# A change to a kernel

A Trainium2 kernel in raw Bass. Each change is traced through the code before it is run; then its result is given, and at the end why.

## The inputs

From the reference program:

~~~python
D_MODEL = 1024
BATCH = 1
SEQ = 256
DEPTH = 1
DEC_BATCH = 8
DEC_SEQ = 8
PAST_LEN = 1024
PAGE_SIZE = 128
HEAD_DIM = 64
MIX_WIDTH = D_MODEL
SB_WIDTH = MIX_WIDTH // 2
DIFF_WIDTH = MIX_WIDTH - SB_WIDTH
SB_HEADS = SB_WIDTH // HEAD_DIM
DIFF_HEADS = DIFF_WIDTH // (2 * HEAD_DIM)
PROJ_WIDTH = 3 * SB_WIDTH + 3 * DIFF_WIDTH
N_EXPERTS = 32
TOP_K = 4
D_FF = D_MODEL
SWIGLU_LIMIT = 7.0
SWIGLU_ALPHA = 1.702
Q_BLOCK = 128
EXPERT_BLOCK = 128
LN_EPS = 1e-5
DEEPNORM_ALPHA = (2.0 * DEPTH) ** 0.25
DEEPNORM_BETA = (8.0 * DEPTH) ** -0.25
NEG_INF = -1e30
kernel_name = "hybrid_sb_diff_moe_deepnorm_step"
~~~

The reference program's inputs, by name, type and shape:

~~~text
x_prompt: float32 [1, 256, 1024]
x_sample: float32 [8, 8, 1024]
cache_sb_k: float32 [1, 80, 128, 8, 64]
cache_sb_v: float32 [1, 80, 128, 8, 64]
cache_diff_k: float32 [1, 80, 128, 4, 2, 64]
cache_diff_v: float32 [1, 80, 128, 4, 128]
page_table: int32 [8, 8]
w_in: float32 [1, 1024, 3072]
lambda_q1: float32 [1, 64]
lambda_k1: float32 [1, 64]
lambda_q2: float32 [1, 64]
lambda_k2: float32 [1, 64]
subln_g: float32 [1, 128]
w_out: float32 [1, 1024, 1024]
ln1_g: float32 [1, 1024]
ln1_b: float32 [1, 1024]
w_router: float32 [1, 1024, 32]
b_router: float32 [1, 32]
w_gate_up: float32 [1, 32, 1024, 2048]
b_gate_up: float32 [1, 32, 2048]
w_down: float32 [1, 32, 1024, 1024]
b_down: float32 [1, 32, 1024]
ln2_g: float32 [1, 1024]
ln2_b: float32 [1, 1024]
~~~

## The kernel

This version passes the check below. Parts that the changes do not touch are left out, as marked.

~~~python
from contextlib import ExitStack
import numpy as np
import concourse.bass as bass
from concourse import mybir
ALU = mybir.AluOpType
ACT = mybir.ActivationFunctionType
AX = mybir.AxisListType
F32 = mybir.dt.float32
I32 = mybir.dt.int32
U32 = mybir.dt.uint32
P = 128
D = 1024
# ... lines 13 to 23 left out
EXPERTS, TOP_K = 32, 4
SLOTS = 64
# ... lines 26 to 28 left out
BANK = 512
# ... lines 30 to 56 left out
        at, n = CONST[name]
# ... lines 58 to 94 left out
class Count:
    def __init__(self, eng, sem):
        self.eng, self.sem, self.n, self.turn = eng, sem, 0, None
    def enter(self, turn, per, start=0):
        self.turn, self.per, self.first, self.start = turn, per, self.n, start
    def leave(self, turns):
        assert self.n - self.first == self.per, (self.sem, self.n - self.first, self.per)
        self.n = self.first + self.per * turns
        self.turn = None
    def wait(self, back=0):
# ... lines 105 to 109 left out
    def mark(self, ins, k=1):
# ... lines 111 to 113 left out
    def link(self, ins):
        self.mark(ins)
        self.wait()
def decoder_step(nc, a, out, consts):
# ... lines 118 to 120 left out
    with ExitStack() as ctx:
        arena = ctx.enter_context(nc.sbuf_tensor("arena", [P, 52800], F32))
        small_i = ctx.enter_context(nc.sbuf_tensor("small_i", [P, 288], I32))
        psum = ctx.enter_context(nc.psum_tensor("psum", [P, 8, BANK], F32))
        top = [0]
        def sem(name):
            return ctx.enter_context(nc.semaphore(name))
        def room(n, at=None):
# ... lines 129 to 242 left out
        one, neg_max, total, factor, coef, neg_lam, lam_e = (
            cols[:, 0:1], cols[:, 1:9], cols[:, 9:17], cols[:, 17:25], cols[:, 25:26], cols[:, 26:27], cols[:, 27:29])
# ... lines 245 to 263 left out
        PIECES = ((0, 0, (0, 2, 4, 6)), (0, 0, (1, 3, 5, 7)), (0, 1, (0, 2)), (0, 1, (1, 3)), (0, 1, (4, 6)), (0, 1, (5, 7)),
                  (1, 0, (0, 2, 1, 3)), (1, 0, (4, 6, 5, 7)), (1, 1, (0, 1)), (1, 1, (2, 3)), (1, 1, (4, 5)), (1, 1, (6, 7)))
        BESIDE, FIRST_DIFF = 8, 6
# ... lines 267 to 272 left out
        def piece_cols(p, t):
            first, n = (4 * (p % 2) if p < BESIDE else 2 * (p - BESIDE)), len(PIECES[p][2])
            return t[:, first:first + n]
# ... lines 276 to 281 left out
        with nc.Block() as block:
            @block.sync
            def _(sp):
# ... lines 285 to 296 left out
                def load_halves(first, end):
                    for i in range(first, end):
# ... lines 299 to 417 left out
            def _(pe):
# ... lines 419 to 449 left out
                def row(n, k, first=False):
                    i = 2 * n + k // 4
                    if first and k % 4 == 0:
# ... lines 453 to 572 left out
                def mix_values(u, pages, last=False):
# ... lines 574 to 586 left out
                    if last:
# ... lines 588 to 726 left out
            def _(act):
# ... lines 728 to 730 left out
                for n, b in enumerate((2, 0, 1)):
                    t0, nt = BLOCKS[b]
                    act.wait_ge(x_turned, n + 1)
                    nc.scalar.activation(xT[:, 0:4, t0:t0 + nt],
                                         psum[:, X_BANKS[n][0], :].rearrange("p (c t) -> p c t", c=4)[:, :, 0:nt], ACT.Copy
# ... lines 736 to 740 left out
                def copy_columns(y, pair):
                    src, ready = side_ready(y, f"columns{pair}")
                    nc.scalar.activation(qkT[:, 2 * y, 2 * pair:2 * pair + 2, :], src.rearrange("p (h t) -> p h t", h=2),
                                         ACT.Copy, scale=Q_SCALE).then_inc(ready, 1)
                def copy_key_rows(y, b):
# ... lines 746 to 748 left out
                    nc.scalar.activation(key_rows, src, ACT.Copy).then_inc(ready, 1)
                def copy_value_rows(y, b):
                    src, ready = side_ready(y, f"values{b}")
                    nc.scalar.activation(v_new[:, b, y * 512:(y + 1) * 512], src, ACT.Copy).then_inc(ready, 1)
                def copy_other_half(y, kind):
# ... lines 754 to 757 left out
                    if kind == 1:
                        ins = nc.scalar.activation(upper[64:128, :], src[0:64, :], ACT.Copy)
                    else:
                        ins = nc.scalar.activation(upper[0:64, :], src[64:128, :], ACT.Copy)
                    ins.then_inc(upper_copied, 1)
                def copy_turned_rows(y, b):
                    src, ready = side_ready(y, f"turn_rows{b}")
                    nc.scalar.activation(qkT[:, 2 * y + 1, :, b * P:(b + 1) * P], src.rearrange("p (h t) -> p h t", h=4),
                                         ACT.Copy).then_inc(ready, 1)
                def copy_turned_samples(y, kind, half):
# ... lines 768 to 770 left out
                    nc.scalar.activation(dst, src[r, :].rearrange("p (j t) -> p j t", j=8), ACT.Copy,
# ... lines 772 to 832 left out
                def copy_weights(u):
# ... lines 834 to 836 left out
                    own.mark(nc.scalar.activation(w_past[u % 2], psum[:, W_BANK, :], ACT.Copy))
                    own.wait()
                    nc.scalar.activation(w_own[u % 2][0:DEC_T, :], psum[0:DEC_T, side_of(u), OWN:OWN + 64], ACT.Copy
                                         ).then_inc(w_copied, 1)
                def rows(u):
# ... lines 842 to 847 left out
                    nc.scalar.activation(o_rows, psum[:, O_BANK, 0:P], ACT.Copy, scale=row_factor[:, 0:1] if y else 1.0
                                         ).then_inc(o_copied, 1)
                def place_queries(u):
# ... lines 851 to 855 left out
                    for i in range(4):
                        r = slice(32 * i, 32 * i + 32)
                        nc.scalar.activation(q_blocks[u % 2][r, :, 8 * i:8 * i + 8], spread[r, y, :, 8 * b:8 * b + 8],
                                             ACT.Copy).then_inc(blocks_ready, 1)
                def place_own_keys(u, h):
# ... lines 861 to 865 left out
                    nc.scalar.activation(T[96:128, 8 * h:8 * h + 8, QUARTER:KEYS_Q],
                                         own_keys[OWN_ROWS[y], 8 * h:8 * h + 8, 8 * b:8 * b + 8], ACT.Copy
# ... lines 868 to 900 left out
                def copy_piece(p):
# ... lines 902 to 905 left out
                    nc.scalar.activation(piece_turned(p)[:, 0:n], psum[:, piece_bank(p), 0:n], ACT.Copy).then_inc(p_copied, 1)
                def store_piece(p):
                    y, qb, maps = PIECES[p]
                    n, first = len(maps) // (1 + y), 4 * y + maps[0] // 2
                    r = slice(0, P) if y else slice(64 * (maps[0] % 2), 64 * (maps[0] % 2) + 64)
                    act.wait_ge(p_mixed, p + 1)
                    nc.scalar.activation(mixT[r, first:first + n, qb * P:(qb + 1) * P],
                                         psum[r, piece_bank(p), 0:n * P].rearrange("p (h q) -> p h q", q=P), ACT.Copy
# ... lines 914 to 1176 left out
        x1 = room(3 * D).rearrange("p (b d) -> p b d", b=3)
# ... lines 1178 to 1182 left out
        places = room(24).rearrange("p (j b k) -> p j b k", j=2, b=3)
        slot_token = room(TABLE_ITEMS)
        sel, slot_in = room(12).rearrange("p (b k) -> p b k", b=3), room(3)
        pick_rows = room(3 * SLOTS).rearrange("p (b s) -> p b s", b=3)
# ... lines 1187 to 1205 left out
        logits = room(EXPERTS)
        picked = room(3 * EXPERTS).rearrange("p (b e) -> p b e", b=3)
        sixties, item, at = (room(4 * EXPERTS).rearrange("p (n e) -> p n e", n=4) for _ in range(3))
        end, begin, first_item, started = (room(EXPERTS) for _ in range(4))
        hot_tmp = room(3 * TOP_K * EXPERTS).rearrange("p (j k e) -> p j k e", j=3, k=TOP_K)
        tables_at = 52800 - max(SLOT, 12 * (SLOTS + TABLE_ITEMS))
        slot_hot = room(12 * SLOTS, at=tables_at).rearrange("p (b k s) -> p b k s", b=3, k=TOP_K)
        item_hot = room(12 * TABLE_ITEMS, at=tables_at + 12 * SLOTS).rearrange("p (b k i) -> p b k i", b=3, k=TOP_K)
        started_col = room(1)
        slot_far = mixT.rearrange("p k t -> p (k t)")[:, SLOT:SLOT + 4 * SLOTS].rearrange("p (k s) -> p k s", k=TOP_K)
        assert top[0] <= tables_at
        squares, r_norm = rT.rearrange("p k t -> p (k t)")[:, 0:4 * TOKENS], rT.rearrange("p k t -> p (k t)")[:, 4 * TOKENS:]
        diffT = mixT[:, 4:8, :].rearrange("p h t -> p (h t)")
        count_i = small_i[:, 76:77]
        first_i = small_i[:, 80:112]
        started_i = small_i[:, 112:176]
        idx8 = small_i[:, 176:200].bitcast(U32).rearrange("p (b k) -> p b k", b=3)
        c_loaded = sem("c_loaded")
        ln_loaded = sem("ln_loaded")
        bias_loaded, xg_turned, xg_copied = sem("bias_loaded"), sem("xg_turned"), sem("xg_copied")
        bias_used, expert_marked = sem("bias_used"), sem("expert_marked")
        sel_done, pick_ready, fetched, xg_ready = sem("sel_done"), sem("pick_ready"), sem("fetched"), sem("xg_ready")
        order = (2, 0, 1)
        squared, marks_set, sums_done, root_ready, heads_normed = (
            sem("squared"), sem("marks_set"), sem("sums_done"), sem("root_ready"), sem("heads_normed"))
        projected = sem("projected")
        half_moved, var_ready, std_ready = sem("half_moved"), sem("var_ready"), sem("std_ready")
        r_ready, r_turned, r_copied, logits_done, rows_ready = (
            sem("r_ready"), sem("r_turned"), sem("r_copied"), sem("logits_done"), sem("rows_ready"))
        places_set, slot_done = sem("places_set"), sem("slot_done")
        router_scaled, router_summed = sem("router_scaled"), sem("router_summed")
        top_ready, logits_read, picked_ready = (
            sem("top_ready"), sem("logits_read"), sem("picked_ready"))
        ranked, table_done, col_ready, col_turned = (
            sem("ranked"), sem("table_done"), sem("col_ready"), sem("col_turned"))
        dve_link = sem("dve_link")
        routed, listed, gates_raised = sem("routed"), sem("listed"), sem("gates_raised")
        one_col = ones[:, 0:1]
        SUM_BANK = (6, 7, 2)
        PROJ_BANK = {0: 4, 1: 0}
        spare = [mixT.rearrange("p k t -> p (k t)")[:, 0:SLOT], ln_rows[:, 0:2, :].rearrange("p n d -> p (n d)")]
        def fetch_block(b, first, last):
            for h in range(2):
                ins = nc.tensor.matmul(psum[64 * h:64 * h + 64, 2, :], pick_rows[:, b, :],
                                       x1[:, b, h * 512:(h + 1) * 512], start=first, stop=last)
            return ins
        def turn_rows():
            pairs = xg.rearrange("p (j q r) -> p j r q", j=2, r=2)
            for c in range(4):
                ins = nc.tensor.transpose(psum[:, 2, c * P:(c + 1) * P], pairs[:, c // 2, c % 2, :], ident)
            ins.then_inc(xg_turned, 1)
        def add_bias():
            for h in range(2):
                for n in range(2):
                    ins = nc.tensor.matmul(psum[64 * h:64 * h + 64, n, :], expert_hot[32 * n:32 * n + 32, :],
                                           biases[32 * n:32 * n + 32, h * 512:h * 512 + 512],
                                           start=True, stop=False)
            ins.then_inc(bias_used, 1)
        def rows_of_item(dve, t):
            nc.vector.scalar_tensor_tensor(out=sel, in0=places[:, 1, :, :], scalar=const["slot"][:, bass.ds(t, 1)],
                                           in1=places[:, 0, :, :], op0=ALU.is_equal, op1=ALU.mult).then_inc(sel_done, 1)
            dve.wait_ge(sel_done, 2 * t - 1)
            nc.vector.tensor_reduce(slot_in, sel, AX.X, ALU.add).then_inc(sel_done, 1)
            dve.wait_ge(sel_done, 2 * t)
            for b in (0, 1, 2):
                nc.vector.tensor_scalar(pick_rows[:, b, :], const["slot1"][:, 0:SLOTS], slot_in[:, b:b + 1], None,
                                        ALU.is_equal).then_inc(pick_ready, 1)
        def mark_expert(number):
            return nc.vector.tensor_scalar(expert_hot[0:2 * EXPERTS, :],
                                           const["row32"][0:2 * EXPERTS, :].to_broadcast([2 * EXPERTS, SLOTS]),
                                           number, None, ALU.is_equal).then_inc(expert_marked, 1)
        top[0] = item_end
        gate_in, up_in, sig, hid, hidT, y_rows = (room(512) for _ in range(6))
        b_down, weightT = room(512), room(TOKENS)
        base = room(3 * D).rearrange("p (b d) -> p b d", b=3)
        scatter = room(TOKENS)
        item_gate = room(3 * TABLE_ITEMS).rearrange("p (b i) -> p b i", b=3)
        gate_tmp = room(TOP_K * TABLE_ITEMS).rearrange("p (k i) -> p k i", k=TOP_K)
        assert top[0] <= tables_at
        b_down_loaded, weight_ready, weight_turned, weight_copied, bias_done, base_ready = (
            sem("b_down_loaded"), sem("weight_ready"), sem("weight_turned"), sem("weight_copied"), sem("bias_done"),
            sem("base_ready"))
        hid_ready, hid_turned, hid_copied, y_copied = (
            sem("hid_ready"), sem("hid_turned"), sem("hid_copied"), sem("y_copied"))
        w_used = {s: sem(f"w_used{s}") for s in range(0, RING, 2)}
        spares_loaded = sem("spares_loaded")
        gate_clamped, sig_ready, e_dve = (
            sem("gate_clamped"), sem("sig_ready"), sem("e_dve"))
        base_set, scatter_ready, combined, drained = (
            sem("base_set"), sem("scatter_ready"), sem("combined"), sem("drained"))
        def items(eng, body, routed):
            body(0, first=True)
            eng.wait_ge(routed, 1)
            extras = eng.value_load(count_i[0:1, 0:1], min_val=0, max_val=MAX_EXTRA)
            with eng.Fori(1, EXPERTS) as t:
                body(t)
            with eng.Fori(0, GROUP) as i:
                with eng.If(i < extras):
                    body(i + EXPERTS)
            with eng.If(extras > GROUP):
                with eng.Fori(GROUP, MAX_EXTRA) as i:
                    with eng.If(i < extras):
                        body(i + EXPERTS)
            return extras
        y_out = sem("y_out")
        last_cols = room(16)
        halves, minus_mean, variance, roots = last_cols[:, 0:6], last_cols[:, 6:9], last_cols[:, 9:12], last_cols[:, 12:15]
        pair = room(P)
        ln_halves = room(D).rearrange("p (n d) -> p n d", n=2)
        off = room(D, at=top[0])
        spare.append(room(SLOT))
        assert top[0] <= tables_at
        spare.append(room(SLOT, at=tables_at))
        last_order = (0, 1, 2)
        mean_set = (4, 6, 7)
        PART = ((5, 6), (3, 4), (5, 6))
        LAST_PART = ((5, 6), (7, 2), (3, 4))
        def products_of(b, banks):
            rows, w = base_of(b)
            if banks[1] == banks[0] + 1:
                return [(rows, psum[:, banks[0]:banks[0] + 2, 0:w])]
            return [(rows[:, h, :], psum[:, banks[h], 0:w]) for h in range(2)]
        def base_of(b):
            w = 256 if b == 2 else 512
            return base[:, b, 0:2 * w].rearrange("p (h d) -> p h d", h=2), w
        with nc.Block() as block:
            @block.sync
            def _(sp):
                sp.dma_start(gain[:, 0:1], a["subln_g"].rearrange("o d -> d o")).then_inc(c_loaded, 16)
                sp.dma_start(w_route.rearrange("p (c j) e -> p c j e", c=2),
                             a["w_router"][0].rearrange("(c p j) e -> p c j e", c=2, p=P)).then_inc(c_loaded, 16)
                sp.dma_start(b_route, a["b_router"].to_broadcast([P, EXPERTS])).then_inc(c_loaded, 16)
                for i, n in enumerate(("ln1_g", "ln1_b")):
                    sp.dma_start(ln_cols[:, i, :].rearrange("p (c j) -> p c j", c=2),
                                 a[n].rearrange("o (c p j) -> p (o c) j", c=2, p=P)).then_inc(c_loaded, 16)
                for b in order:
                    sp.dma_start(x_again[0:BLOCKS[b][1], b, :], x_dram[b]).then_inc(x_loaded[b], 16)
# ... lines 1343 to 1385 left out
            def _(pe):
# ... lines 1387 to 1422 left out
                        ins = nc.tensor.matmul(psum[0:nt, 2, 0:EXPERTS], rT[:, k, t0:t0 + nt], w_scaled[:, 0, k, :],
                                               start=(k == 0), stop=(k == KD - 1))
                    ins.then_inc(logits_done, 1)
                def keep_warm(n, w=BANK):
                    for _ in range(n):
                        nc.tensor.matmul(psum[:, 5, 0:w], ident, tab[:, 0:w], start=True, stop=True)
                project_samples(range(2, 4))
                project(1, 0, range(0, 4))
                pe.wait_ge(heads_normed, 1)
                pe.wait_ge(w_out_loaded[1], 32)
                project_samples(range(4, KD)).then_inc(projected, 1)
                pe.wait_ge(router_scaled, 1)
                nc.tensor.matmul(psum[:, 2, 0:2 * EXPERTS], ones, w_sums.rearrange("p n e -> p (n e)"), start=True, stop=True
                                 ).then_inc(router_summed, 1)
                project(0, 0, range(4, KD)).then_inc(projected, 1)
                turn_r(0, 0)
                turn_r(0, 1)
                project(0, 1, range(4, KD)).then_inc(projected, 1)
                route(0)
                turn_r(1, 0)
                turn_r(1, 1)
                def rank(n, m):
                    nt = BLOCKS[order[m]][1]
                    return nc.tensor.matmul(psum[:, 3 if n < 2 else 4, n % 2 * EXPERTS:(n % 2 + 1) * EXPERTS],
                                            const["up_to"][0:nt, :] if m == n else ones[0:nt, :],
                                            picked[0:nt, order[m], :], start=(m == 0 and n < 2), stop=(m == n < 2 or n == 3))
                project(1, 0, range(4, KD)).then_inc(projected, 1)
                pe.wait_ge(picked_ready, 1)
                rank(0, 0).then_inc(ranked, 1)
                project(1, 1, range(0, 4))
                route(1)
                project(1, 1, range(4, 7))
                pe.wait_ge(picked_ready, 2)
                rank(1, 0)
                rank(1, 1).then_inc(ranked, 1)
                project(1, 1, range(7, KD)).then_inc(projected, 1)
                turn_r(2, 0)
                for m in range(2):
                    nt = BLOCKS[order[m]][1]
                    both = picked[0:nt, order[m], :].rearrange("p (o e) -> p o e", o=1).to_broadcast([nt, 2, EXPERTS])
                    nc.tensor.matmul(psum[:, 4, 0:2 * EXPERTS], ones[0:nt, :], both, start=(m == 0), stop=False)
                turn_r(2, 1)
                route(2)
                pe.wait_ge(expert_marked, 1)
                pe.wait_ge(bias_loaded, 32)
                add_bias()
                keep_warm(1)
                pe.wait_ge(picked_ready, 3)
                for n in (2, 3):
                    ins = rank(n, 2)
                ins.then_inc(ranked, 1)
                pe.wait_ge(pick_ready, 2)
                pe.wait_ge(pool_done, 4)
                pe.wait_ge(rows_ready, 4)
                fetch_block(order[0], first=True, last=False)
                fetch_block(order[1], first=False, last=False)
                keep_warm(1)
                pe.wait_ge(pick_ready, 3)
                pe.wait_ge(rows_ready, 6)
                fetch_block(order[2], first=False, last=True).then_inc(fetched, 1)
                keep_warm(1, 256)
                pe.wait_ge(xg_ready, 1)
                turn_rows()
                keep_warm(1)
                pe.sem_inc(combined, SEED)
                def turn(t):
                    pe.wait_ge(xg_ready, t + 1)
                    turn_rows()
                def fetch(t):
                    pe.wait_ge(pick_ready, 3 * t + 3)
                    for b in range(3):
                        ins = fetch_block(b, first=(b == 0), last=(b == 2))
                    ins.then_inc(fetched, 1)
                def tables():
                    for n, b in enumerate(order):
                        nt = BLOCKS[b][1]
                        pe.wait_ge(slot_done, 8 * n + 8)
                        pe.wait_ge(places_set, n + 4)
                        for k in range(TOP_K):
                            ins = nc.tensor.matmul(psum[0:SLOTS, 3, 0:TABLE_ITEMS], slot_hot[0:nt, b, k, :], item_hot[0:nt, b, k, :],
                                                   start=(n == 0 and k == 0), stop=(n == 2 and k == TOP_K - 1))
                    ins.then_inc(table_done, 1)
                def list_items():
                    pe.wait_ge(col_ready, 1)
                    nc.tensor.matmul(psum[0:2 * EXPERTS, 4, 0:TABLE_ITEMS],
                                     started_col[0:TABLE_ITEMS, :].to_broadcast([TABLE_ITEMS, 2 * EXPERTS]),
                                     ident[0:TABLE_ITEMS, 0:TABLE_ITEMS], start=True, stop=True).then_inc(col_turned, 1)
                def turn_gates():
                    pe.wait_ge(listed, 1)
                    pe.wait_ge(weight_ready, 1)
                    for b in range(3):
                        nt = BLOCKS[b][1]
                        ins = nc.tensor.transpose(psum[0:EXPERTS, 4, b * P:b * P + nt], weight[0:nt, b, :],
                                                  ident[0:nt, 0:nt])
                    ins.then_inc(weight_turned, 1)
                def down_bias(b, banks):
                    t0, nt = BLOCKS[b]
                    for h in range(2):
                        r = slice(EXPERTS * h, EXPERTS * h + EXPERTS)
                        if b < 2:
                            ins = nc.tensor.matmul(psum[:, banks[h], :], weightT[r, t0:t0 + nt], b_down[r, :],
                                                   start=True, stop=True)
                        else:
                            for c in range(2):
                                ins = nc.tensor.matmul(psum[64 * c:64 * c + 64, banks[h], 0:256], weightT[r, t0:t0 + nt],
                                                       b_down[r, c * 256:c * 256 + 256], start=True, stop=True)
                    ins.then_inc(bias_done, 1)
                def scatter_rows(b, banks):
                    t0, nt = BLOCKS[b]
                    for h in range(2):
                        r = slice(64 * h, 64 * h + 64)
                        if b < 2:
                            ins = nc.tensor.matmul(psum[:, banks[h], :], scatter[r, t0:t0 + nt], y_rows[r, :],
                                                   start=True, stop=True)
                        else:
                            for c in range(2):
                                ins = nc.tensor.matmul(psum[64 * c:64 * c + 64, banks[h], 0:256], scatter[r, t0:t0 + nt],
                                                       y_rows[r, c * 256:c * 256 + 256], start=True, stop=True)
                    ins.then_inc(combined, 1)
                def body(t, first=False):
                    pe.wait_ge(xg_copied, t + 1)
                    loaded = 16 if first else pe.value_load(started_i[0:1, bass.ds(t, 1)], min_val=16, max_val=16 * EXPERTS)
                    for k in range(KD):
# ... lines 1546 to 1555 left out
                        if k == 3 and first:
                            list_items()
                        if k == 6 and first:
                            tables()
                    fetch(t + 1)
                    if first:
                        turn_gates()
                    else:
                        pe.wait_ge(y_copied, t)
                        pe.wait_ge(scatter_ready, t)
                        pe.wait_ge(drained, 3 * t + (SEED - 3))
# ... lines 1567 to 1573 left out
                    if first:
# ... lines 1575 to 1579 left out
                    else:
                        pe.wait_ge(drained, 3 * t + (SEED - 2))
# ... lines 1582 to 1586 left out
                    if first:
# ... lines 1588 to 1603 left out
                    if first:
                        pe.wait_ge(base_ready, 3)
                extras = items(pe, body, routed)
                pe.wait_ge(drained, 3 * extras + (3 * EXPERTS + SEED - 3))
                pe.wait_ge(scatter_ready, extras + EXPERTS)
# ... lines 1609 to 1618 left out
            def _(act):
# ... lines 1620 to 1633 left out
                def copy_r(n, g):
                    t0, nt = BLOCKS[order[n]]
                    act.wait_ge(r_turned, 2 * n + g + 1)
                    nc.scalar.activation(rT[:, 4 * g:4 * g + 4, t0:t0 + nt],
                                         psum[:, 6 + g, :].rearrange("p (c t) -> p c t", c=4)[:, :, 0:nt],
                                         ACT.Copy).then_inc(r_copied, 1)
                act.wait_ge(projected, 1)
                nc.scalar.activation(res[0:64, 0, 512:1024], psum[64:128, 3, :], ACT.Copy).then_inc(half_moved, 1)
                for n in range(3):
                    if n < 2:
                        std(n)
                    copy_r(n, 0)
                    copy_r(n, 1)
                std(2)
                def slot_hots(n):
                    b = order[n]
                    nt = BLOCKS[b][1]
                    act.wait_ge(projected, 5)
                    act.wait_ge(places_set, n + 1)
                    for k in range(TOP_K):
                        nc.scalar.activation(slot_far[0:nt, k, :], const["slot1"][0:nt, 0:SLOTS], ACT.Abs, scale=-1.0,
                                             bias=places[0:nt, 0, b, k:k + 1]).then_inc(slot_done, 1)
                    act.wait_ge(slot_done, 8 * n + 4)
                    for k in range(TOP_K):
                        nc.scalar.activation(slot_hot[0:nt, b, k, :], slot_far[0:nt, k, :], ACT.Relu,
                                             scale=const["minus_token2"][0:nt, b:b + 1],
                                             bias=const["token2"][0:nt, b:b + 1]).then_inc(slot_done, 1)
                    act.wait_ge(slot_done, 8 * n + 8)
                slot_hots(0)
                slot_hots(1)
                def copy_rows(t):
                    act.wait_ge(fetched, t + 1)
                    nc.scalar.activation(xg, psum[:, 2, :], ACT.Copy).then_inc(xg_ready, 1)
                def copy_x(t):
                    act.wait_ge(xg_turned, t + 1)
                    nc.scalar.activation(xgT, psum[:, 2, :], ACT.Copy).then_inc(xg_copied, 1)
                copy_rows(0)
                copy_x(0)
                for n, b in enumerate(order):
                    nt = BLOCKS[b][1]
                    act.wait_ge(top_ready, n + 1)
                    nc.scalar.activation(gates[0:nt, b, :], top8[0:nt, b, 0:TOP_K], ACT.Exp,
                                         bias=norm_cols[0:nt, 24 + b:25 + b],
                                         accum_out=norm_cols[0:nt, 28 + b:29 + b]).then_inc(gates_raised, 1)
                slot_hots(2)
                for b in range(2):
                    nc.scalar.activation(base[:, b, :], x1[:, b, :], ACT.Copy, scale=DEEP).then_inc(base_set, 1)
                for c in range(2):
                    nc.scalar.activation(base_of(2)[0][64 * c:64 * c + 64],
                                         x1[0:64, 2, :].rearrange("p (h c d) -> p c h d", h=2, c=2)[:, c],
                                         ACT.Copy, scale=DEEP).then_inc(base_set, 1)
                nc.scalar.activation(norm_cols[:, 2:3], norm_cols[:, 0:1], ACT.Sigmoid)
                def body(t, first=False):
                    if first:
                        act.wait_ge(gate_clamped, 1)
                        nc.scalar.activation(sig, gate_in, ACT.Sigmoid, scale=SIG_ALPHA).then_inc(sig_ready, 1)
                        copy_rows(1)
                        act.wait_ge(weight_turned, 1)
                        for c in range(2):
                            nc.scalar.activation(weightT[EXPERTS * c:EXPERTS * c + EXPERTS, :], psum[0:EXPERTS, 4, 0:TOKENS],
                                                 ACT.Copy).then_inc(weight_copied, 1)
                    else:
                        act.wait_ge(gate_clamped, t + 1)
                        nc.scalar.activation(sig, gate_in, ACT.Sigmoid, scale=SIG_ALPHA).then_inc(sig_ready, 1)
                        copy_rows(t + 1)
                    copy_x(t + 1)
                    act.wait_ge(hid_turned, t + 1)
                    nc.scalar.activation(hidT, psum[:, 7, :], ACT.Copy).then_inc(hid_copied, 1)
                    act.wait_ge(w_used[RING - 2], t + 1)
                    if not first:
                        act.wait_ge(combined, 3 * t + SEED)
                    nc.scalar.activation(y_rows, psum[:, 7, :], ACT.Copy).then_inc(y_copied, 1)
                items(act, body, routed)
                for n, b in enumerate(last_order):
                    act.wait_ge(var_ready, mean_set[b])
                    w = 512 if b == 2 else D
                    nc.scalar.activation(off[:, 0:w], base[:, b, 0:w], ACT.Square, bias=minus_mean[:, b:b + 1],
                                         accum_out=variance[:, b:b + 1]).then_inc(std_ready, 1)
                    act.wait_ge(std_ready, 3 + n + 1)
                for b in last_order:
                    if b == 2:
                        act.wait_ge(sums_done, 5)
                    nc.scalar.activation(roots[:, b:b + 1], psum[:, 6, 0:1] if b == 2 else variance[:, b:b + 1], ACT.Sqrt,
                                         scale=1.0 / D, bias=norm_cols[:, 0:1]).then_inc(std_ready, 1)
            @block.gpsimd
            def _(pool):
                nc.gpsimd.memset(x1[64:P, 2, :], 0.0).then_inc(pool_done, 1)
                pool.wait_ge(routed, 1)
                done = pool.value_load(first_i[0:1, 1:2], min_val=1, max_val=EXPERTS + MAX_EXTRA)
                pool.wait_ge(spares_loaded, 64)
                for j in range(4):
                    if j % 2 == 0:
                        pool.wait_ge(w_used[KD + j], done)
                    nc.gpsimd.tensor_copy(slot[KD + j], spare[j]).then_inc(w_loaded[KD + j // 2 * 2], 8)
            @block.vector
            def _(dve):
                link = Count(dve, dve_link)
                nc.vector.tensor_tensor(squares, diffT, diffT, ALU.mult).then_inc(squared, 1)
                nc.vector.memset(norm_cols[:, 0:1], EPS).then_inc(marks_set, 1)
                nc.vector.memset(ones, 1.0).then_inc(marks_set, 1)
                link.mark(nc.vector.memset(places, 0.0))
# ... lines 1735 to 1784 left out
                def off_mean(n, c):
                    b = order[n]
                    nt = BLOCKS[b][1]
                    if n == 0 and c == 0:
                        dve.wait_ge(ln_loaded, 64)
                    link.mark(nc.vector.scalar_tensor_tensor(out=x1[0:nt, b, half(c)], in0=r_of(n)[:, half(c)],
                                                             scalar=column(n, 8 + 2 * n), in1=ln_rows[0:nt, 0, half(c)],
                                                             op0=ALU.subtract, op1=ALU.mult))
# ... lines 1793 to 1801 left out
                def scale(n, c):
                    b = order[n]
                    nt = BLOCKS[b][1]
                    x = x1[0:nt, b, half(c)]
# ... lines 1806 to 1825 left out
                def slots_of(first, end):
                    two, n = slice(first, end), end - first
                    rank = psum[:, 3 if end < 4 else 4, first % 2 * EXPERTS:(first % 2 + n) * EXPERTS].rearrange(
# ... lines 1829 to 1836 left out
                def first_rows(n):
# ... lines 1838 to 1841 left out
                    nc.vector.tensor_scalar(pick_rows[:, b, :], const["slot1"][:, 0:SLOTS], slot_in[:, b:b + 1], None,
                                            ALU.is_equal).then_inc(pick_ready, 1)
                def places_of(n, j, t):
                    b = order[n]
                    nt = BLOCKS[b][1]
                    link.wait()
                    link.link(nc.vector.tensor_tensor(hot_tmp[0:nt, n], hot[0:nt, b, :, :],
                                                      t[0:nt, n:n + 1, :].to_broadcast([nt, TOP_K, EXPERTS]), ALU.mult))
                    link.link(nc.vector.tensor_reduce(places[0:nt, j, b, :], hot_tmp[0:nt, n], AX.X, ALU.add))
                def item_hots(n):
                    b = order[n]
                    nt = BLOCKS[b][1]
                    nc.vector.tensor_tensor(
                        item_hot[0:nt, b, :, :],
                        const["slot"][0:nt, 0:TABLE_ITEMS].rearrange("p (o i) -> p o i", o=1).to_broadcast([nt, TOP_K, TABLE_ITEMS]),
                        places[0:nt, 1, b, :].rearrange("p (k o) -> p k o", o=1).to_broadcast([nt, TOP_K, TABLE_ITEMS]),
                        ALU.is_equal).then_inc(places_set, 1)
                residual(0, 0)
                residual(0, 1)
                mean_and_variance(0)
                off_mean(0, 0)
                off_mean(0, 1)
                inverse_root(0)
                scale(0, 0)
                scale(0, 1)
                residual(1, 0)
                residual(1, 1)
                pick(0)
                mean_and_variance(1)
                off_mean(1, 0)
                off_mean(1, 1)
                inverse_root(1)
                scale(1, 0)
                scale(1, 1)
                residual(2, 0)
                dve.wait_ge(ranked, 1)
                first_rows(0)
                slots_of(0, 1)
                places_of(0, 0, at)
                dve.sem_inc(places_set, 1)
                pick(1)
                dve.wait_ge(ranked, 2)
                first_rows(1)
                slots_of(1, 2)
                residual(2, 1)
                mean_and_variance(2)
                places_of(1, 0, at)
                dve.sem_inc(places_set, 1)
                inverse_root(2)
                pick(2)
                off_mean(2, 0)
                dve.wait_ge(ranked, 3)
                first_rows(2)
                off_mean(2, 1)
                scale(2, 0)
                link.wait()
                scale(2, 1)
                expert = const["slot"][:, 0:EXPERTS]
                slots_of(2, 4)
                places_of(2, 0, at)
                dve.sem_inc(places_set, 1)
                link.link(nc.vector.tensor_tensor_scan(out=end, data0=one_col.to_broadcast([P, EXPERTS]),
                                                       data1=sixties[:, 3, :], initial=0.0, op0=ALU.mult, op1=ALU.add))
                link.link(nc.vector.tensor_tensor(begin, end, sixties[:, 3, :], ALU.subtract))
                link.link(nc.vector.tensor_tensor(first_item, begin, expert, ALU.add))
                link.mark(nc.vector.tensor_copy(count_i, end[:, EXPERTS - 1:EXPERTS]))
                link.mark(nc.vector.tensor_copy(first_i, first_item))
                link.link(nc.vector.tensor_scalar(started, first_item, const["row"], None, ALU.is_le))
                dve.sem_inc(routed, 1)
                nc.vector.tensor_reduce(started_col, started, AX.X, ALU.add).then_inc(col_ready, 1)
                link.link(nc.vector.tensor_tensor(item[:, 0:3, :], sixties[:, 0:3, :],
                                                  first_item.rearrange("p (o e) -> p o e", o=1).to_broadcast([P, 3, EXPERTS]),
                                                  ALU.add))
                for n in range(3):
                    places_of(n, 1, item)
                for n in range(3):
                    item_hots(n)
                dve.wait_ge(fetched, 1)
                rows_of_item(dve, 1)
                def list_items():
                    dve.wait_ge(col_turned, 1)
                    link.mark(nc.vector.tensor_scalar(started_i[0:1, :], psum[0:1, 4, 0:TABLE_ITEMS], 16.0, None, ALU.mult))
                    link.link(nc.vector.tensor_scalar(item_expert[0:2 * EXPERTS, :], psum[0:2 * EXPERTS, 4, 0:TABLE_ITEMS],
                                                      -1.0, None, ALU.add))
                    dve.sem_inc(listed, 1)
                def drain(b, col, banks):
                    for rows, products in products_of(b, banks):
                        ins = nc.vector.scalar_tensor_tensor(out=rows, in0=products, scalar=item_gate[:, b, col],
                                                             in1=rows, op0=ALU.mult, op1=ALU.add)
                    return ins
                for n, b in enumerate(order):
                    nt = BLOCKS[b][1]
                    dve.wait_ge(gates_raised, n + 1)
                    link.link(nc.vector.reciprocal(norm_cols[0:nt, 32 + b:33 + b], norm_cols[0:nt, 28 + b:29 + b]))
                    link.link(nc.vector.tensor_scalar(gates[0:nt, b, :], gates[0:nt, b, :],
                                                      norm_cols[0:nt, 32 + b:33 + b], None, ALU.mult))
                    if b == 2:
                        link.link(nc.vector.tensor_copy(gates[64:128, 2, :], gates[0:64, 2, :]))
                        link.link(nc.vector.tensor_copy(places[64:128, 1, 2, :], places[0:64, 1, 2, :]))
                    for k in range(TOP_K):
                        link.mark(nc.vector.tensor_scalar(gate_tmp[:, k, :], const["slot"][:, 0:TABLE_ITEMS],
                                                          places[:, 1, b, k:k + 1], gates[:, b, k:k + 1],
                                                          ALU.is_equal, ALU.mult))
                    link.wait()
                    link.link(nc.vector.tensor_reduce(item_gate[:, b, :], gate_tmp.rearrange("p k i -> p i k"),
                                                      AX.X, ALU.add))
                list_items()
                for b in order:
                    nt = BLOCKS[b][1]
                    for k in range(TOP_K):
                        if k == 0:
                            ins = nc.vector.tensor_scalar(weight[0:nt, b, :], hot[0:nt, b, 0, :], gates[0:nt, b, 0:1],
                                                          None, ALU.mult)
                        else:
                            ins = nc.vector.scalar_tensor_tensor(out=weight[0:nt, b, :], in0=hot[0:nt, b, k, :],
                                                                 scalar=gates[0:nt, b, k:k + 1], in1=weight[0:nt, b, :],
                                                                 op0=ALU.mult, op1=ALU.add)
                        link.link(ins)
                dve.sem_inc(weight_ready, 1)
                for c in range(2):
                    nc.vector.tensor_tensor(pair[:, 64 * c:64 * c + 64], ident[:, 0:64], ident[:, 64:128], ALU.add
                                            ).then_inc(marks_set, 1)
                dve.sem_inc(drained, SEED)
                def body(t, first=False):
                    if first:
                        dve.wait_ge(table_done, 1)
                        for c in range(2):
                            nc.vector.tensor_copy(slot_token[64 * c:64 * c + 64, :], psum[0:SLOTS, 3, 0:TABLE_ITEMS]
                                                  ).then_inc(table_done, 1)
                        dve.wait_ge(table_done, 3)
                        dve.wait_ge(base_set, 4)
                    else:
                        dve.wait_ge(fetched, t + 1)
                        rows_of_item(dve, t + 1)
                    dve.wait_ge(bias_used, t + 1)
                    mark_expert(item_expert[0:2 * EXPERTS, bass.ds(t + 1, 1)])
                    dve.wait_ge(w_used[KD - 2], t + 1)
                    nc.vector.tensor_scalar(gate_in, psum[:, 0, :], LIMIT, None, ALU.min).then_inc(gate_clamped, 1)
                    nc.vector.tensor_scalar(up_in, psum[:, 1, :], LIMIT, -LIMIT, ALU.min, ALU.max).then_inc(e_dve, 1)
                    dve.wait_ge(gate_clamped, t + 1)
                    dve.wait_ge(e_dve, 2 * t + 1)
                    nc.vector.scalar_tensor_tensor(out=up_in, in0=up_in, scalar=1.0, in1=gate_in,
                                                   op0=ALU.add, op1=ALU.mult).then_inc(e_dve, 1)
                    dve.wait_ge(e_dve, 2 * t + 2)
                    dve.wait_ge(sig_ready, t + 1)
                    nc.vector.tensor_tensor(hid, up_in, sig, ALU.mult).then_inc(hid_ready, 1)
                    if first:
# ... lines 1989 to 1994 left out
                    else:
                        dve.wait_ge(drained, 3 * t + (SEED - 3))
                        for b in range(3):
                            dve.wait_ge(combined, 3 * t + (b + SEED - 2))
                            drain(b, bass.ds(t - 1, 1), PART[b]).then_inc(drained, 1)
                    nc.vector.tensor_scalar(scatter, const["tokens"], slot_token[:, bass.ds(t, 1)], None, ALU.is_equal
                                            ).then_inc(scatter_ready, 1)
                extras = items(dve, body, routed)
                dve.wait_ge(drained, 3 * extras + (3 * EXPERTS + SEED - 3))
                dve.wait_ge(ln_loaded, 128)
                last = bass.ds(extras + (EXPERTS - 1), 1)
                for n, b in enumerate((0, 2, 1)):
                    dve.wait_ge(combined, 3 * extras + (3 * EXPERTS + n + SEED - 2))
                    for h, (rows, products) in enumerate(products_of(b, LAST_PART[b])):
                        ins = nc.vector.scalar_tensor_tensor(out=rows, in0=products, scalar=item_gate[:, b, last], in1=rows,
# ... lines 2010 to 2071 left out
~~~

## The check

Each version is built for the chip and then run in the instruction-level simulator with its race detector on. The run must end, and the outputs must be finite and agree with the reference within bounds. A version can fail by a data race, a semaphore race, a deadlock, NaN or inf, wrong values, a read of memory that it has not written, or a refusal by the build. The simulator fills memory that was never written with NaN and refuses most reads of bytes that still belong to an earlier tile.

## Change 1, to the kernel above

~~~diff
--- before.py
+++ after.py
@@ -1249,6 +1249,13 @@
                 ins = nc.tensor.matmul(psum[64 * h:64 * h + 64, 2, :], pick_rows[:, b, :],
                                        x1[:, b, h * 512:(h + 1) * 512], start=first, stop=last)
             return ins
+        def fetch_samples():
+            for h in range(2):
+                for c in range(2):
+                    ins = nc.tensor.matmul(psum[64 * h:64 * h + 64, 2, c * 256:c * 256 + 256],
+                                           pick_rows[64 * c:64 * c + 64, 2, :], x1[64 * c:64 * c + 64, 2, h * 512 + c * 256:h * 512 + c * 256 + 256],
+                                           start=False, stop=True)
+            return ins
         def turn_rows():
             pairs = xg.rearrange("p (j q r) -> p j r q", j=2, r=2)
             for c in range(4):
@@ -1291,8 +1298,8 @@
         spares_loaded = sem("spares_loaded")
         gate_clamped, sig_ready, e_dve = (
             sem("gate_clamped"), sem("sig_ready"), sem("e_dve"))
-        base_set, scatter_ready, combined, drained = (
-            sem("base_set"), sem("scatter_ready"), sem("combined"), sem("drained"))
+        samples_doubled, base_set, scatter_ready, combined, drained = (
+            sem("samples_doubled"), sem("base_set"), sem("scatter_ready"), sem("combined"), sem("drained"))
         def items(eng, body, routed):
             body(0, first=True)
             eng.wait_ge(routed, 1)
@@ -1490,9 +1497,10 @@
                     turn_rows()
                 def fetch(t):
                     pe.wait_ge(pick_ready, 3 * t + 3)
-                    for b in range(3):
-                        ins = fetch_block(b, first=(b == 0), last=(b == 2))
-                    ins.then_inc(fetched, 1)
+                    for b in range(2):
+                        fetch_block(b, first=(b == 0), last=False)
+                    pe.wait_ge(samples_doubled, 1)
+                    fetch_samples().then_inc(fetched, 1)
                 def tables():
                     for n, b in enumerate(order):
                         nt = BLOCKS[b][1]
@@ -1682,6 +1690,8 @@
                     nc.scalar.activation(base_of(2)[0][64 * c:64 * c + 64],
                                          x1[0:64, 2, :].rearrange("p (h c d) -> p c h d", h=2, c=2)[:, c],
                                          ACT.Copy, scale=DEEP).then_inc(base_set, 1)
+                far = x1[:, 2, :].rearrange("p (h c d) -> p c h d", h=2, c=2)[:, 1]
+                nc.scalar.activation(far[64:128], far[0:64], ACT.Copy).then_inc(samples_doubled, 1)
                 nc.scalar.activation(norm_cols[:, 2:3], norm_cols[:, 0:1], ACT.Sigmoid)
                 def body(t, first=False):
                     if first:
@@ -1916,6 +1926,7 @@
                     places_of(n, 1, item)
                 for n in range(3):
                     item_hots(n)
+                link.link(nc.vector.tensor_copy(places[64:128, :, 2, :], places[0:64, :, 2, :]))
                 dve.wait_ge(fetched, 1)
                 rows_of_item(dve, 1)
                 def list_items():
@@ -1937,7 +1948,6 @@
                                                       norm_cols[0:nt, 32 + b:33 + b], None, ALU.mult))
                     if b == 2:
                         link.link(nc.vector.tensor_copy(gates[64:128, 2, :], gates[0:64, 2, :]))
-                        link.link(nc.vector.tensor_copy(places[64:128, 1, 2, :], places[0:64, 1, 2, :]))
                     for k in range(TOP_K):
                         link.mark(nc.vector.tensor_scalar(gate_tmp[:, k, :], const["slot"][:, 0:TABLE_ITEMS],
                                                           places[:, 1, b, k:k + 1], gates[:, b, k:k + 1],
~~~

### Trace

1. The diff, hunk by hunk.
 - New `fetch_samples`: four matmuls into `psum[..., 2, ...]` (bank 2), with K = 64 from partitions 64c of `pick_rows[:, 2, :]` and `x1[:, 2, :]`, `start=False, stop=True`.
 - New semaphore `samples_doubled`.
 - `fetch(t)`: blocks 0 and 1 through `fetch_block`, then a wait on `samples_doubled` and `fetch_samples()`.
 - ACT: a copy of `far[0:64]` into `far[64:128]` (part of `x1`), incrementing `samples_doubled`.
 - DVE: `places[64:128, :, 2, :]` copied from rows 0:64, both j, before `rows_of_item(dve, 1)`.
 - DVE: the later copy of `places[64:128, 1, 2, :]` removed.

2. Does the split product compute the same sum? `fetch_block` for b = 2 contracted 128 rows, of which rows 64:128 of `x1` were zero (`memset(x1[64:P, 2, :], 0.0)`). Now c = 0 multiplies rows 0:64 by columns h*512..+256 and writes bank columns 0:256. c = 1 multiplies rows 64:128 by columns h*512+256..+256 and writes bank columns 256:512. `far` selects c = 1 of the view `(h c d)` with d = 256, so columns 256:512 and 768:1024, exactly what c = 1 reads: x1 columns 256:512 for h = 0 and 768:1024 for h = 1. The arithmetic agrees.

3. Do `pick_rows[64:128, 2, :]` hold the sample slots? `rows_of_item` forms `sel` from `places[:, 1, ...]` and `places[:, 0, ...]` on all 128 partitions, then `slot_in` and `pick_rows[:, b, :]`. The copy duplicates j = 0 and j = 1 and goes through `link.link`, which marks and waits, before `rows_of_item(dve, 1)`. Its sources come from `places_of(2, 0, at)` and `places_of(n, 1, item)`, each ended by `link.link`. Rows 64:128 were initialised by `memset(places, 0.0)`. The duplicate is in place, for t = 1 and for every later t, since no printed line rewrites `places`.

4. Does the copy disturb a reader of `places`? ACT `slot_hots(2)` reads `places[0:nt, 0, b, k:k+1]` with nt = 64 for the sample block, as `x1[0:64, 2]` and the `gates[0:64, 2, :]` copy indicate; the new write is to 64:128. `item_hots` also reads `0:nt`. The later gate loop reads `places[:, 1, b, ...]` on all rows, after the new copy, which contains the removed one. That removal loses nothing.

5. Is the first fetch harmed by the overwritten zeros? It still uses `fetch_block(order[2], ...)` and reads `x1[64:128, 2]`. ACT reaches the new copy only after `copy_rows(0)`, which does `act.wait_ge(fetched, t + 1)` with t = 0, and `fetched` rises on the last matmul of that fetch. PE had waited on `pool_done` 4 and `rows_ready` 6 before it, so the memset and the DVE writes also precede the ACT copy. The read-before-overwrite is ordered.

6. Can `samples_doubled` block? PE waits for it in `fetch(1)`, inside `body(0)`. ACT needs `top_ready`, `places_set`, `slot_done` and `projected` 5 first; all come from DVE and PE work ahead of that fetch. PE's `tables()` already waits for `slot_done`, and between `slot_hots(2)` and the new increment ACT runs only the `base` copies, without a printed wait. The count goes 0 to 1 once and every later wait of 1 is met. No cycle, no ambiguous increment.

7. Are the operands legal? ACT copies a 64-partition operand from start 0 to start 64 in SBUF, the sort of move the unchanged `base_of(2)` copies make. DVE has one input and a different output quadrant, so it is not an instruction with two SBUF inputs in different quadrants. The matmuls have lhsT [64, 64] and rhs [64, 256], row start 0 or 64 and output start 0 or 64, all on 32-row boundaries; 256 fp32 columns stay inside bank 2.

8. Do the accumulate flags hold? For b = 0, `start=True` covers all 512 columns of each 64-row half, so the bits are set on both halves; b = 1 adds with `start=False`; by the bits, each of the four new matmuls adds with `start=False` to its own 256 columns. There is no second `start` between, so no bits are cleared. The last matmul carries `fetched`, and DVE rewrites `pick_rows` only after `fetched`.

9. May the four matmuls write bank 2 when they do? The order is (h, c) = (0,0), (0,1), (1,0), (1,1). (0,0) reads array rows 0:64 and writes partitions 0:64 of bank 2, columns 0:256. (0,1) reads array rows 64:128 and writes partitions 0:64 of bank 2, columns 256:512. These are two row tiles of one 64-row tiling, the same column tile, the same bank and the same quadrants 0 and 1. (1,0) and (1,1) repeat it in quadrants 2 and 3.

10. Does anything keep the pair apart? Disjoint columns do not: the Trainium skill's PSUM page says a different address in the same bank × quadrant still collides, and that two TensorE writes from different row tiles of one tiling mode into one bank × quadrant raise `PSUM_COLLISION`, leaving the synchronisation to software. Queue order does not either: the skill's TensorE page has matmuls on different row groups running concurrently, starting about 4 ns apart, while 256 columns take over 100 ns even at 2.4 GHz. No wait stands between the matmuls in `fetch_samples`; the only one, on `samples_doubled`, precedes all four.

11. Is the same pairing elsewhere in printed code? `add_bias` takes rows `32 * n` and writes bank `n`; `down_bias` and `scatter_rows` take rows by h and write `banks[h]`. In each, a row tile has its own bank, and only column tiles share one. `fetch_samples` is the first place with c choosing both the row tile and merely the columns of one bank. The conflict of step 9 therefore stays open.

12. Weighing. The duplication, the semaphore and the sums close in steps 2 to 8. The fault found is the unordered write pair from row tiles 0 and 64 into bank 2, which `fetch(1)` meets on every schedule and every later trip repeats. The forecast is a PSUM bank conflict reported as a race. The remaining doubt is whether the race detector distinguishes row tiles in one TensorE queue.

Verdict before the run: it fails with a data race (chance of passing: 27 in 100).

### Result

The version failed with a data race.

~~~text
PsumBankConflict: PSUM bank conflict (core 0): PE WRITE(psum) and the earlier PE WRITE(psum) both use PSUM bank 2, partitions 0-31, and nothing orders them: the earlier instruction is PE instruction #1651 and engine PE is only synchronized with PE instructions through #1600. PSUM collision: two Tensor Engine matmuls from different row tiles (stationary operands at SBUF partitions 0 and 64, tiling mode 64x64) write the same PSUM bank quadrant (partitions 0-63 and 0-63) without ordering. The PE array runs different row tiles of one tiling mode concurrently; on trn2 this is NRT error 1004 (PSUM_COLLISION) at 4 or more fp32 columns per matmul and silently wrong sums at 1-2 columns.
Prior Instruction I-3970 :  PE Matmult wait:S[samples_doubled]>=1 out=[dt.float32@psum_set+1024:[[4096, 64], [1, 256]]] in=[dt.float32@arena_set+31332:[[52800, 64], [1, 256]], dt.float32@arena_set+37239:[[52800, 64], [1, 64]]] start_tensor_calc=False stop_tensor_calc=True tile_size=(64, 64) tile_position=(0, 0) 
Current Instruction I-3971 :  PE Matmult out=[dt.float32@psum_set+1280:[[4096, 64], [1, 256]]] in=[dt.float32@arena_set+3410788:[[52800, 64], [1, 256]], dt.float32@arena_set+3416439:[[52800, 64], [1, 64]]] start_tensor_calc=False stop_tensor_calc=True tile_size=(64, 64) tile_position=(64, 0) 
~~~

## Trying a fix

Steps 9 and 10 found this: I-3970 and I-3971 are (h, c) = (0, 0) and (0, 1), row tiles 0 and 64, both writing bank 2, partitions 0-63. Each output half needs one row tile; choosing rows by h, as `scatter_rows` does, avoids an added wait.

~~~diff
--- before.py
+++ after.py
@@ -1252,8 +1252,7 @@
         def fetch_samples():
             for h in range(2):
-                for c in range(2):
-                    ins = nc.tensor.matmul(psum[64 * h:64 * h + 64, 2, c * 256:c * 256 + 256],
-                                           pick_rows[64 * c:64 * c + 64, 2, :], x1[64 * c:64 * c + 64, 2, h * 512 + c * 256:h * 512 + c * 256 + 256],
-                                           start=False, stop=True)
+                r = slice(64 * h, 64 * h + 64)
+                ins = nc.tensor.matmul(psum[r, 2, :], pick_rows[r, 2, :], x1[r, 2, h * 512:(h + 1) * 512],
+                                       start=False, stop=True)
             return ins
         def turn_rows():
@@ -1691,5 +1690,5 @@
                                          x1[0:64, 2, :].rearrange("p (h c d) -> p c h d", h=2, c=2)[:, c],
                                          ACT.Copy, scale=DEEP).then_inc(base_set, 1)
-                far = x1[:, 2, :].rearrange("p (h c d) -> p c h d", h=2, c=2)[:, 1]
+                far = x1[:, 2, 512:1024]
                 nc.scalar.activation(far[64:128], far[0:64], ACT.Copy).then_inc(samples_doubled, 1)
                 nc.scalar.activation(norm_cols[:, 2:3], norm_cols[:, 0:1], ACT.Sigmoid)
~~~

The sample matmuls now use row tile 0 for partitions 0:64 and row tile 64 for 64:128, so no bank quadrant meets both. The copy supplies columns 512:1024, exactly what h = 1 reads, and the semaphore counts stay. The remaining risk is the detector's view of the 128-row matmul of block 1, followed by row tile 64 in the same upper quadrants. The differing tiling modes make that conflict unlikely. Chance of passing: 87 in 100.

The patched version passed the check.

The run confirms that the patch cures the fault without added order; the patched version was not run on a chip. The samples keep their 64-row contraction, but only the c split is given up: two 512-column matmuls replace four. Both row tiles still share bank 2, in separate quadrants, which the detector accepts. "Each output half needs one row tile" is too strong: a wait between the pair would also order it.

## Why change 1 failed

The deciding rule is in the message and on the Trainium skill's PSUM page: different row tiles of one tiling mode may not write one bank × quadrant at the same time, disjoint columns included, and software must order them. Before the change, `fetch_block` contracted all 128 rows, so it had no pair of row tiles. A chip would be harmed too: the page measures error 1004 at 4 or more columns. This version on a chip: not run.

The trace in hindsight. The forecast was right; steps 9 and 10 decided it. The second operands bear out step 2's slices: less 64 rows of 52800 they are +31588, 256 past +31332, and +37239. One clause of step 6 is false: it says that all four semaphores come from DVE and PE work, but `slot_done` is raised by ACT's own activations in `slot_hots`. ACT's waits on it are for its own earlier work, so the step's conclusion stands. Steps 3, 4 and 5 each misread an index: `order = (2, 0, 1)`, so position 0, not 2, is the sample block. In step 3, the sample block's j = 0 places come from `places_of(0, 0, at)`; `places_of(2, 0, at)` writes block 1. In step 4, `slot_hots(0)` is the reader of the sample block, on rows 0:64; `slot_hots(2)` reads block 1, whose places the new copy does not touch. In step 5, `fetch_block(order[0], ...)` reads `x1[64:128, 2]`, after the waits on `pool_done` 4 and `rows_ready` 4; the wait on `rows_ready` 6 comes later. The three conclusions stand: `places_of(0, 0, at)` ends in `link.link` before the new copy, the copy writes only rows 64:128, and `fetched` rises after the whole first fetch.

The result settles step 12's doubt: the detector does distinguish row tiles within the TensorE queue. The failing run stopped at this pair, so its outputs were never compared with the reference. The patched version keeps the duplicated `places`, the ACT copy after the first fetch and the wait on `samples_doubled`, and its pass agrees with the conclusions of steps 3 to 6 on them. It does not test step 2's split by c, since its matmuls and its copy take other columns. Step 4's 64-row sample block was inferred from neighbouring copies, because the definition of `BLOCKS` is left out. The trace named no second fault, and the patched version showed none.

To carry over. When a TensorE contraction is split by partition range, check that matmuls of different row tiles of one tiling mode write different PSUM banks or quadrants, or are ordered by a wait or an explicit drain; disjoint columns of one bank are not enough.
